# A change to a kernel

A Trainium2 kernel in Tile for eight cores. Each change is traced through the code before it is run; then its result is given, and at the end why.

## The inputs

From the reference program:

~~~python
D_MODEL = 2048
BATCH = 1
SEQ = 1024
DEPTH = 1
MIX_WIDTH = D_MODEL
DA_HEADS = 8
DA_HEAD_DIM = 64
DA_WIDTH = DA_HEADS * 2 * DA_HEAD_DIM
GDN_HEADS = 8
GDN_HEAD_DIM = 128
GDN_WIDTH = GDN_HEADS * GDN_HEAD_DIM
CONV_K = 4
GDN_CHUNK = 64
Q_BLOCK = 128
REL_BUCKETS = 32
REL_MAX_DIST = 128
RMS_EPS = 1e-6
NEG_INF = -1e30
IN_COLS = 4 * DA_WIDTH + 4 * GDN_WIDTH + 2 * GDN_HEADS
kernel_name = "hymba_diffattn_gdn_hybrid"
_drawn_inputs = setup_float32
def setup_float32(seed: int = 0) -> dict:
    key = jax.random.key(0)
    ks = jax.random.split(key, 16)
    f32 = jnp.float32
    x = jax.random.normal(ks[0], (BATCH, SEQ, D_MODEL), f32)
    norm_w = 1.0 + 0.02 * jax.random.normal(ks[1], (DEPTH, D_MODEL), f32)
    w_in = jax.random.normal(ks[2], (DEPTH, D_MODEL, IN_COLS), f32) * (D_MODEL ** -0.5)
    w_out = jax.random.normal(ks[3], (DEPTH, MIX_WIDTH, D_MODEL), f32) * (MIX_WIDTH ** -0.5)
    lambda_q1 = 0.1 * jax.random.normal(ks[4], (DEPTH, DA_HEAD_DIM), f32)
    lambda_k1 = 0.1 * jax.random.normal(ks[5], (DEPTH, DA_HEAD_DIM), f32)
    lambda_q2 = 0.1 * jax.random.normal(ks[6], (DEPTH, DA_HEAD_DIM), f32)
    lambda_k2 = 0.1 * jax.random.normal(ks[7], (DEPTH, DA_HEAD_DIM), f32)
    da_subln_w = 1.0 + 0.02 * jax.random.normal(ks[8], (DEPTH, 2 * DA_HEAD_DIM), f32)
    rel_bias = 0.5 * jax.random.normal(ks[9], (REL_BUCKETS, DA_HEADS), f32)
    conv_w = jax.random.normal(ks[10], (DEPTH, CONV_K, 3 * GDN_WIDTH), f32) * (CONV_K ** -0.5)
    a_log = jnp.log(jax.random.uniform(ks[11], (DEPTH, GDN_HEADS), f32, 1.0, 16.0))
    dt_bias = 0.1 * jax.random.normal(ks[12], (DEPTH, GDN_HEADS), f32)
    gdn_norm_w = 1.0 + 0.02 * jax.random.normal(ks[13], (DEPTH, GDN_HEAD_DIM), f32)
    final_norm_w = 1.0 + 0.02 * jax.random.normal(ks[14], (D_MODEL,), f32)
    return {"x": x, "norm_w": norm_w, "w_in": w_in, "w_out": w_out,
            "lambda_q1": lambda_q1, "lambda_k1": lambda_k1, "lambda_q2": lambda_q2, "lambda_k2": lambda_k2,
            "da_subln_w": da_subln_w, "rel_bias": rel_bias, "conv_w": conv_w, "a_log": a_log,
            "dt_bias": dt_bias, "gdn_norm_w": gdn_norm_w, "final_norm_w": final_norm_w}
def setup_float32(seed=0):
    import zlib
    import numpy as np
    out = dict(_drawn_inputs(seed))
    spreads = {}
    factors = {'norm_w': 3.085,
     'lambda_k1': 5.876,
     'lambda_q2': 6.25,
     'da_subln_w': 8.0,
     'dt_bias': 8.0,
     'gdn_norm_w': 8.0,
     'final_norm_w': 2.785}
    for name, (base, spread) in spreads.items():
        noise = np.random.default_rng([zlib.crc32(name.encode()), seed]).standard_normal(out[name].shape)
        drawn = base * np.exp(spread * noise) if base else spread * noise
        out[name] = __import__('jax').numpy.asarray(drawn.astype(out[name].dtype))
    for name, factor in factors.items():
        out[name] = (out[name] * factor).astype(out[name].dtype)
    return out
def setup_inputs():
    return {k: jnp.asarray(v).astype(jnp.bfloat16) for k, v in setup_float32(0).items()}
~~~

## The kernel

This version passes the check below.

~~~python
import math
import numpy as np
import ml_dtypes
import concourse.bass as bass
import concourse.tile as tile
from concourse import mybir
BF = mybir.dt.bfloat16
F32 = mybir.dt.float32
ALU = mybir.AluOpType
ACT = mybir.ActivationFunctionType
AX = mybir.AxisListType
T = 1024
D = 2048
KT = 16
NB = 8
EPS = 1e-6
LAMBDA_INIT = 0.8 - 0.6 * math.exp(-0.3 * 0)
CORES = ("core_a", "core_b", "hbm")
GROUPS = [list(range(8))]
NXP = 4
PIECES = [(0, 1), (2, 3), (4, 5), (6,), (7,)]
MASKED = -1e30
def input_shard_spec():
    return {
        "w_out": (None, None, CORES),
        "rel_bias": (None, CORES),
        "a_log": (None, CORES),
        "dt_bias": (None, CORES),
        "final_norm_w": (CORES,),
    }
def _bucket(n):
    n = np.maximum(n, 0)
    large = 16 + (np.log(np.maximum(n, 16).astype(np.float32) / np.float32(16)) / np.float32(math.log(128 / 16)) * np.float32(16)).astype(np.int32)
    large = np.minimum(large, 31)
    return np.where(n < 16, n, large)
def _consts():
    p = np.arange(128)
    ident = np.eye(128, dtype=np.float32)
    upper = (p[:, None] <= p[None, :]).astype(np.float32)
    masks = [((p[:, None] // 16 == p[None, :] // 16) & (p[:, None] > p[None, :]))]
    for b in (16, 32, 64):
        masks.append((p[:, None] // (2 * b) == p[None, :] // (2 * b)) & (p[:, None] // b > p[None, :] // b))
    causal = np.where(p[:, None] >= p[None, :], 0.0, MASKED)
    place = np.zeros((128, 2, 192), np.float32)
    place[p, p // 64, 64 + p % 64] = 1.0
    place = place.reshape(128, 384)
    f = np.concatenate([ident, np.ones((128, 128)), upper, causal], axis=1).astype(np.float32)
    b = np.concatenate([ident, np.ones((128, 128)), place, ident[::-1]] + [m for m in masks] + [m.T for m in masks], axis=1).astype(ml_dtypes.bfloat16)
    m = np.arange(1152)
    dist = 1023 - m
    oh = np.zeros((33, 1152), np.float32)
    bk = _bucket(dist)
    ok = dist >= 0
    oh[bk[ok], m[ok]] = 1.0
    oh[32, m[~ok]] = 1.0
    return f, b, oh.astype(ml_dtypes.bfloat16)
def kernel(tc, ins, outs):
    nc = tc.nc
    x = ins["x"][0, :, :]
    w_in = ins["w_in"][0, :, :]
    w_out = ins["w_out"][0, :, :]
    out = outs[0][0, :, :]
    cf_np, cb_np, oh_np = _consts()
    cf_d = nc.inline_tensor(cf_np, name="cf_const")
    cb_d = nc.inline_tensor(cb_np, name="cb_const")
    oh_d = nc.inline_tensor(oh_np, name="oh_const")
    rb_d = nc.dram_tensor("rb_scratch", [1, 1152], BF)
    pid = nc.partition_id()
    import contextlib
    es = contextlib.ExitStack()
    with es:
        const = es.enter_context(tc.sbuf_pool(name="const", bufs=1))
        big = es.enter_context(tc.sbuf_pool(name="big", bufs=1))
        wk = es.enter_context(tc.sbuf_pool(name="wk", bufs=2))
        psum = es.enter_context(tc.psum_pool(name="psum", bufs=2))
        ees = contextlib.ExitStack()
        early = ees.enter_context(tc.sbuf_pool(name="early", bufs=1))
        wv = w_in[:, 0:8192].rearrange("(k p) (s c) -> p k s c", p=128, s=8)
        wg = early.tile([128, KT, 3, 128], BF, name="wg")
        wqk = big.tile([128, KT, 2, 128], BF, name="wqk", tag="wqk")
        wx = big.tile([128, KT, 3, 128], BF, name="wx")
        wab = early.tile([128, KT, 16], BF, name="wab")
        xg0 = [big.tile([128, 8, 4, 64], BF, name=f"xg0{j}", tag=f"xg0{j}") for j in range(NXP)]
        xg1 = [big.tile([128, 8, 8, 64], BF, name=f"xg1{j}") for j in range(2)]
        xo = early.tile([128, D], BF, name="xo")
        xTo = early.tile([128, 2, KT, 64], BF, name="xTo")
        def xsl(kt, h, r0, r1):
            if h:
                return xg1[kt // 8][:, r0:r1, kt % 8, :]
            return xg0[kt // 4][:, r0:r1, kt % 4, :]
        def xrhs(kt, h):
            return xsl(kt, h, 0, 8)
        def wsec(dst, s0, s1, d0, k0, k1):
            for s in range(s0, s1):
                nc.sync.dma_start(out=dst[:, k0:k1, d0 + s - s0, :], in_=wv[:, k0:k1, s, bass.ds(pid * 128, 128)])
        cb = const.tile([128, 11 * 128 + 384], BF, name="cb")
        ident = cb[:, 0:128]
        onesb = cb[:, 128:256]
        place = cb[:, 256:640].rearrange("p (h c) -> p h c", h=2)
        flip = cb[:, 640:768]
        masks = [cb[:, 768 + i * 128:896 + i * 128] for i in range(4)]
        masksT = [cb[:, 1280 + i * 128:1408 + i * 128] for i in range(4)]
        cf = const.tile([128, 512], F32, name="cf")
        identf, onesf, upperf, causal = (cf[:, i * 128:(i + 1) * 128] for i in range(4))
        vrow = const.tile([32, 128], BF, name="vrow")
        nc.vector.memset(vrow[:], 0.0)
        for h in range(2):
            nc.sync.dma_start(out=xo[h * 64:(h + 1) * 64, :], in_=x[bass.ds(pid * 64 + h * 512, 64), :])
        nc.scalar.dma_start(out=cb[:, 0:128], in_=cb_d[:, 0:128])
        nc.scalar.dma_start(out=vrow[0:16, :], in_=ins["norm_w"][0, :].rearrange("(k p) -> k p", p=128))
        wsec(wg, 4, 7, 0, 0, 4)
        nc.scalar.dma_start(out=wab[:], in_=w_in[:, 8192:8208].rearrange("(k p) c -> p k c", p=128))
        nc.scalar.dma_start(out=vrow[16:28, :], in_=ins["conv_w"][0, :, :].rearrange("j (s c) -> (j s) c", c=1024)[:, bass.ds(pid * 128, 128)])
        nc.scalar.dma_start(out=vrow[28:29, :], in_=ins["da_subln_w"][:, :])
        nc.scalar.dma_start(out=vrow[29:30, :], in_=ins["gdn_norm_w"][:, :])
        ad = const.tile([128, 2], BF, name="ad")
        nc.scalar.dma_start(out=ad[:, 0:1], in_=ins["a_log"][:, :].to_broadcast([128, 1]))
        nc.scalar.dma_start(out=ad[:, 1:2], in_=ins["dt_bias"][:, :].to_broadcast([128, 1]))
        neghalf = const.tile([128, 16], F32, name="neghalf")
        nc.gpsimd.memset(neghalf[:], -0.5)
        sqo = big.tile([128, KT, 2, 128], BF, name="sqo", tag="wqk")
        rown = const.tile([128, 4], F32, name="rown")
        nc.scalar.activation(sqo[:, 0:8, :, :].rearrange("p a b c -> p (a b c)"), xo[:], ACT.Square, accum_out=rown[:, 0:1])
        nc.gpsimd.tensor_scalar(rown[:, 1:2], rown[:, 0:1], 1.0 / D, EPS, ALU.mult, ALU.add)
        nc.gpsimd.tensor_tensor(rown[:, 2:3], rown[:, 1:2], neghalf[:, 0:1], ALU.pow)
        wsec(wg, 4, 7, 0, 4, 8)
        nc.sync.dma_start(out=cb[:, 128:640], in_=cb_d[:, 128:640])
        nc.sync.dma_start(out=cf[:, 0:256], in_=cf_d[:, 0:256])
        wsec(wg, 4, 7, 0, 8, 12)
        wsec(wg, 4, 7, 0, 12, 16)
        nc.sync.dma_start(out=cf[:, 256:], in_=cf_d[:, 256:])
        nc.sync.dma_start(out=cb[:, 640:], in_=cb_d[:, 640:])
        lamv = const.tile([128, 4, 64], BF, name="lamv")
        for i, n in enumerate(("lambda_q1", "lambda_k1", "lambda_q2", "lambda_k2")):
            nc.sync.dma_start(out=lamv[:, i, :], in_=ins[n][0:1, :].to_broadcast([128, 64]))
        fw = const.tile([128, 256], BF, name="fw")
        nc.sync.dma_start(out=fw[:], in_=ins["final_norm_w"][:].unsqueeze(0).to_broadcast([128, 256]))
        rbt = const.tile([33, 1], BF, name="rbt")
        nc.vector.memset(rbt[:], MASKED)
        nc.sync.dma_start(out=rbt[0:32, :], in_=ins["rel_bias"][:, :])
        oht = early.tile([33, 1152], BF, name="oht")
        nc.sync.dma_start(out=oht[:], in_=oh_d[:, :])
        pe_order = tc.manual_schedule(engines={mybir.EngineType.PE})
        pe_order.__enter__()
        vt = const.tile([128, 32], F32, name="vt")
        vt_ps = psum.tile([128, 16], BF, name="vt_ps", tag="sc")
        nc.tensor.transpose(vt_ps[:], vrow[0:16, :], ident[0:16, 0:16])
        nc.vector.tensor_copy(vt[:, 0:16], vt_ps[:])
        arecv = const.tile([128, 8, 6], BF, name="arecv")
        asend = const.tile([128, 8, 6], BF, name="asend")
        def own(k0):
            tp = psum.tile([128, 4, 128], BF, name="tpo", tag="sc")
            for k in range(4):
                nc.tensor.transpose(tp[:, k, :], xo[:, (k0 + k) * 128:(k0 + k + 1) * 128], ident)
            nc.vector.tensor_tensor(xTo[:, :, k0:k0 + 4, :], tp[:].rearrange("p k (h t) -> p h k t", h=2), vt[:, k0:k0 + 4].unsqueeze(1).unsqueeze(3).to_broadcast([128, 2, 4, 64]), ALU.mult)
        acc = [[None] * 3, [None] * 3]
        def p1(h, s, kt):
            if kt == 0:
                acc[h][s] = psum.tile([128, 512], F32, name="acc", tag="gd1" if (h, s) in ((0, 2), (1, 1)) else "pj")
            nc.tensor.matmul(acc[h][s][:].rearrange("p (a b) -> p a b", b=64), lhsT=wg[:, kt, s, :], rhs=xrhs(kt, h), start=kt == 0, stop=kt == KT - 1)
        with tc.collective(replica_groups=GROUPS, shared_outs=[t[:] for t in xg0 + xg1] + [arecv[:]], sems=NXP + 3) as cc:
            for j in range(NXP):
                own(4 * j)
                inc = cc.remote_dma_broadcast_einops(xg0[j][:], xTo[:, 0, 4 * j:4 * j + 4, :], remote_sem=cc.sems[j], repeat="R p k t -> S p R k t")
                cc.wait_inc(cc.sems[j], inc, acquire=[xg0[j][:]])
            vt_ps2 = psum.tile([128, 32], BF, name="vt_ps2", tag="sc")
            nc.tensor.transpose(vt_ps2[:], vrow[:], ident[0:32, 0:32])
            nc.vector.tensor_copy(vt[:, 16:32], vt_ps2[:, 16:32])
            nc.vector.tensor_scalar(vt[:, 28:29], vt[:, 28:29], 1.0 - LAMBDA_INIT, None, ALU.mult)
            abo_ps = psum.tile([128, 16], F32, name="abo_ps", tag="gd0")
            for kt in range(KT):
                for h in range(2):
                    nc.tensor.matmul(abo_ps[h * 64:h * 64 + 64, :], lhsT=xTo[:, h, kt, :], rhs=wab[:, kt, :], start=kt == 0, stop=kt == KT - 1)
            abo = const.tile([128, 8, 3], F32, name="abo")
            nc.vector.tensor_scalar(abo[:, :, 0:2], abo_ps[:].rearrange("p (j h) -> p h j", j=2), rown[:, 2:3], None, ALU.mult)
            nc.vector.tensor_copy(abo[:, :, 2:3], rown[:, 2:3].unsqueeze(1).to_broadcast([128, 8, 1]))
            nc.vector.tensor_copy(asend[:, :, 0:3], abo[:])
            nc.vector.tensor_tensor(asend[:, :, 3:6], abo[:], asend[:, :, 0:3], ALU.subtract)
            dgw = [[None] * 4 for _ in range(3)]
            for s in (1, 0, 2):
                for j in range(4):
                    d = early.tile([128, 128], BF, name=f"dgw{s}{j}")
                    nc.vector.tensor_scalar(d[:], ident, vt[:, 16 + 3 * j + s:17 + 3 * j + s], None, ALU.mult)
                    dgw[s][j] = d
            inc = cc.remote_dma_broadcast_einops(arecv[:], asend[:], remote_sem=cc.sems[NXP], rearrange="R p S f -> S p R f")
            cc.wait_inc(cc.sems[NXP], inc, acquire=[arecv[:]])
            for j in range(2):
                inc = cc.remote_dma_broadcast_einops(xg1[j][:], xTo[:, 1, 8 * j:8 * j + 8, :], remote_sem=cc.sems[NXP + 1 + j], repeat="R p k t -> S p R k t")
                cc.wait_inc(cc.sems[NXP + 1 + j], inc, acquire=[xg1[j][:]])
        for w, n in ((wqk, 2), (wx, 3)):
            for i in range(n):
                nc.vector.tensor_copy(w[:, 0, i, 0:1], arecv[:, 0, 0:1])
        wsec(wqk, 0, 2, 0, 0, KT)
        wsec(wx, 2, 4, 0, 0, KT)
        wsec(wx, 7, 8, 2, 0, KT)
        for kt in range(KT - 2):
            for s in range(3):
                p1(0, s, kt)
        rstd_bc = big.tile([128, T], F32, name="rstd_bc")
        def rstd_row(h):
            rb_ps = psum.tile([128, 512], F32, name="rb_ps", tag="gd0")
            for l in range(2):
                dg = early.tile([128, 8, 64], BF, name="dg", bufs=2)
                nc.vector.tensor_tensor(dg[:], place[:, h, 64:128].unsqueeze(1).to_broadcast([128, 8, 64]), arecv[:, :, 2 + 3 * l:3 + 3 * l].to_broadcast([128, 8, 64]), ALU.mult)
                nc.tensor.matmul(rb_ps[:].rearrange("p (r i) -> p r i", r=8), lhsT=onesb, rhs=dg[:], start=l == 0, stop=l == 1)
            nc.scalar.copy(rstd_bc[:, h * 512:(h + 1) * 512], rb_ps[:])
        rstd_row(0)
        sel = psum.tile([128, 2, 4, 6], F32, name="sel", tag="sc")
        for h in range(2):
            nc.tensor.matmul(sel[:, h, :, :], lhsT=place[:, h, 64:192], rhs=arecv[:, 0::2, :], start=True, stop=False)
            nc.tensor.matmul(sel[:, h, :, :], lhsT=place[:, h, 0:128], rhs=arecv[:, 1::2, :], start=False, stop=True)
        abr = const.tile([128, NB, 6], F32, name="abr")
        nc.vector.tensor_copy(abr[:], sel[:].rearrange("p h b f -> p (h b) f"))
        nc.vector.tensor_tensor(abr[:, :, 0:3], abr[:, :, 0:3], abr[:, :, 3:6], ALU.add)
        ab = abr[:, :, 0:2]
        rstd = const.tile([128, NB], F32, name="rstd")
        nc.vector.tensor_copy(rstd[:], abr[:, :, 2])
        ea = const.tile([128, 1], F32, name="ea")
        dtb = const.tile([128, 1], F32, name="dtb")
        nc.vector.tensor_copy(dtb[:], ad[:, 1:2])
        beta = const.tile([128, NB], F32, name="beta")
        sp = const.tile([128, 4, NB], F32, name="sp")
        gdec = const.tile([128, NB], F32, name="gdec")
        nc.scalar.activation(ea[:], ad[:, 0:1], ACT.Exp)
        nc.scalar.activation(beta[:], ab[:, :, 0], ACT.Exp, scale=-1.0)
        nc.vector.tensor_scalar(beta[:], beta[:], 1.0, None, ALU.add)
        nc.vector.reciprocal(beta[:], beta[:])
        nc.vector.tensor_scalar(sp[:, 0, :], ab[:, :, 1], dtb[:], None, ALU.add)
        nc.vector.tensor_scalar(sp[:, 1, :], sp[:, 0, :], 0.0, None, ALU.max)
        nc.scalar.activation(sp[:, 2, :], sp[:, 0, :], ACT.Abs)
        nc.scalar.activation(sp[:, 2, :], sp[:, 2, :], ACT.Exp, scale=-1.0)
        nc.scalar.activation(sp[:, 3, :], sp[:, 2, :], ACT.Ln, bias=1.0)
        nc.vector.tensor_tensor(gdec[:], sp[:, 1, :], sp[:, 3, :], ALU.add)
        nc.vector.tensor_scalar(gdec[:], gdec[:], ea[:], -1.0, ALU.mult, ALU.mult)
        nbeta = const.tile([128, NB], F32, name="nbeta")
        nc.vector.tensor_scalar(nbeta[:], beta[:], -1.0, None, ALU.mult)
        hbeta = const.tile([128, NB], F32, name="hbeta")
        nc.vector.tensor_scalar(hbeta[:], beta[:], 0.5, None, ALU.mult)
        gcol = const.tile([128, NB], F32, name="gcol")
        def bc4(col, n=4):
            return col.unsqueeze(2).to_broadcast([128, n, 128])
        glast = const.tile([128, NB], F32, name="glast")
        Dm, Dn, eG = [], [], []
        def decay_sums():
            gc_ps = psum.tile([128, NB], F32, name="gc_ps", tag="sc")
            nc.tensor.matmul(gc_ps[:], lhsT=upperf, rhs=gdec[:], start=True, stop=True)
            nc.vector.tensor_copy(gcol[:], gc_ps[:])
        def decay(h):
            hs = slice(h * 4, h * 4 + 4)
            gr_ps = psum.tile([128, 4, 128], F32, name="gr_ps", tag="sc")
            gu = early.tile([128, 4, 128], F32, name="gu", bufs=1)
            nc.vector.tensor_tensor(gu[:], upperf.unsqueeze(1).to_broadcast([128, 4, 128]), bc4(gdec[:, hs]), ALU.mult)
            nc.tensor.matmul(gr_ps[:], lhsT=onesf, rhs=gu[:], start=True, stop=True)
            nc.vector.tensor_copy(glast[:, hs], gr_ps[:, :, 127])
            md = early.tile([128, 4, 128], F32, name="md", bufs=2)
            nc.vector.tensor_tensor(md[:], causal.unsqueeze(1).to_broadcast([128, 4, 128]), gr_ps[:], ALU.subtract)
            Dh = big.tile([128, 4, 128], BF, name=f"Dm{h}")
            Nh = big.tile([128, 4, 128], BF, name=f"Dn{h}")
            eh = big.tile([128, 4, 128], BF, name=f"eG{h}")
            nc.scalar.activation(eh[:], gr_ps[:], ACT.Exp)
            for c in range(4):
                nc.scalar.activation(Dh[:, c, :], md[:, c, :], ACT.Exp, bias=gcol[:, h * 4 + c:h * 4 + c + 1])
            nc.vector.tensor_tensor(Nh[:], Dh[:], bc4(nbeta[:, hs]), ALU.mult)
            Dm.append(Dh)
            Dn.append(Nh)
            eG.append(eh)
        pre = [early.tile([128, T + 3], BF, name=f"pre{s}") for s in range(3)]
        for s in range(3):
            nc.gpsimd.memset(pre[s][:, 0:3], 0.0)
        G = [{}, {}]
        def conv(g, fill):
            d = G[g]
            tag = f"gd{g}"
            for s in (1, 0, 2):
                nc.vector.tensor_tensor(pre[s][:, 3 + g * 512:3 + (g + 1) * 512], acc[g][s][:], rstd_bc[:, g * 512:(g + 1) * 512], ALU.mult)
            us = d["us"] = {}
            for s in (1, 0, 2):
                ps = psum.tile([128, 512], F32, name="cv", tag=tag)
                for j in range(4):
                    nc.tensor.matmul(ps[:], lhsT=dgw[s][j][:], rhs=pre[s][:, j + g * 512:j + (g + 1) * 512], start=j == 0, stop=j == 3)
                th = early.tile([128, 512], F32, name="cth", bufs=2)
                nc.scalar.activation(th[:], ps[:], ACT.Tanh, scale=0.5)
                u = early.tile([128, 4, 128], BF, name=f"u{s}", bufs=1 if s == 2 else 2)
                nc.vector.scalar_tensor_tensor(u[:].rearrange("p a b -> p (a b)"), th[:], 1.0, ps[:], ALU.add, ALU.mult)
                fill(s)
                us[s] = u
        for kt in range(KT - 2, KT):
            for s in range(3):
                p1(0, s, kt)
        for kt in range(8):
            p1(1, 1, kt)
        rest = list(range(8, KT))
        def fill(s):
            if s == 0:
                decay_sums()
                decay(0)
            if s == 2:
                p1(1, 1, rest.pop(0))
                p1(1, 1, rest.pop(0))
                decay(1)
        conv(0, fill)
        for kt in rest:
            p1(1, 1, kt)
        rstd_row(1)
        pe_order.__exit__(None, None, None)
        expg = const.tile([128, NB], F32, name="expg")
        egl = const.tile([128, NB], F32, name="egl")
        kdf = const.tile([128, NB], F32, name="kdf")
        bge = const.tile([128, NB], F32, name="bge")
        nc.scalar.activation(expg[:], gcol[:], ACT.Exp)
        nc.scalar.activation(egl[:], glast[:], ACT.Exp)
        nc.vector.tensor_tensor(kdf[:], glast[:], gcol[:], ALU.subtract)
        nc.scalar.activation(kdf[:], kdf[:], ACT.Exp)
        nc.vector.tensor_tensor(bge[:], beta[:], expg[:], ALU.mult)
        def prep(g):
            d = G[g]
            tag = f"gd{g}"
            gs = slice(g * 4, g * 4 + 4)
            us = d["us"]
            st_ps = psum.tile([128, 2, 4], F32, name="st_ps", tag=tag)
            for i, s in enumerate((1, 0)):
                sq = early.tile([128, 4, 128], BF, name="sq")
                nc.scalar.activation(sq[:], us[s][:], ACT.Square)
                for c in range(4):
                    nc.tensor.matmul(st_ps[:, i, c:c + 1], lhsT=sq[:, c, :], rhs=onesb[:, 0:1], start=True, stop=True)
            rqk = const.tile([128, 2, 4], F32, name=f"rqk{g}")
            nc.vector.tensor_scalar(rqk[:, 0, :], st_ps[:, 0, :], 4.0 * EPS, None, ALU.add)
            nc.vector.tensor_scalar(rqk[:, 1, :], st_ps[:, 1, :], 128.0, 512.0 * EPS, ALU.mult, ALU.add)
            for i in range(2):
                nc.gpsimd.tensor_tensor(rqk[:, i, :], rqk[:, i, :], neghalf[:, 0:4], ALU.pow)
            tok = {}
            for nm, s, sc in (("k", 1, rqk[:, 0, :]), ("q", 0, rqk[:, 1, :]), ("v", 2, hbeta[:, gs])):
                tp = psum.tile([128, 4, 128], BF, name="tpk", tag=tag)
                for c in range(4):
                    nc.tensor.transpose(tp[:, c, :], us[s][:, c, :], ident)
                o = big.tile([128, 4, 128], BF, name=f"tok_{nm}{g}")
                nc.vector.tensor_tensor(o[:], tp[:], bc4(sc), ALU.mult)
                tok[nm] = o
                if nm != "v":
                    tp = psum.tile([128, 4, 128], BF, name="tph", tag=tag)
                    for c in range(4):
                        nc.tensor.transpose(tp[:, c, :], o[:, c, :], ident)
                    o2 = big.tile([128, 4, 128], BF, name=f"hT_{nm}{g}")
                    nc.scalar.copy(o2[:], tp[:])
                    tok[nm + "T"] = o2
            d["khT"], d["qhT"], d["vb"] = tok["kT"], tok["qT"], tok["v"]
            d["kbg"] = big.tile([128, 4, 128], BF, name=f"kbg{g}")
            nc.gpsimd.tensor_tensor(d["kbg"][:], tok["k"][:], bc4(bge[:, gs]), ALU.mult)
            d["kdec"] = tok["k"]
            nc.gpsimd.tensor_tensor(tok["k"][:], tok["k"][:], bc4(kdf[:, gs]), ALU.mult)
            d["qgT"] = eG[g]
            nc.gpsimd.tensor_tensor(eG[g][:], tok["qT"][:], eG[g][:], ALU.mult)
        def invert(g):
            d = G[g]
            tag = f"gd{g}"
            khT, qhT, kbg = d["khT"], d["qhT"], d["kbg"]
            YT = d["YT"] = big.tile([128, 4, 128], BF, name=f"YT{g}", tag=f"tok_q{g}")
            nwT = d["nwT"] = big.tile([128, 4, 128], BF, name=f"nwT{g}", tag=f"hT_k{g}")
            qkT = d["qkT"] = big.tile([128, 4, 128], BF, name=f"qkT{g}")
            pool = early if g == 0 else wk
            def gp(dt=F32):
                return psum.tile([128, 4, 128], dt, name="gp", tag=tag)
            def st(nm):
                if nm in ("N1T", "N2T", "N3T"):
                    return pool.tile([128, 4, 128], BF, name=nm, bufs=1)
                return pool.tile([128, 4, 128], BF, name="st", bufs=8)
            def mm4(lhs, rhs, dt=F32):
                ps = gp(dt)
                for c in range(4):
                    nc.tensor.matmul(ps[:, c, :], lhsT=lhs[:, c, :], rhs=rhs[:, c, :], start=True, stop=True)
                return ps
            def tr4(a):
                ps = gp(BF)
                for c in range(4):
                    nc.tensor.transpose(ps[:, c, :], a[:, c, :], ident)
                return ps
            def ev(nm, ps, eng):
                o = st(nm)
                if eng == "a":
                    nc.scalar.copy(o[:], ps[:])
                else:
                    nc.vector.tensor_copy(o[:], ps[:])
                return o
            def evadd(nm, ps, a):
                o = st(nm)
                nc.vector.tensor_tensor(o[:], ps[:], a[:], ALU.add)
                return o
            def mask(nm, a, m, eng):
                o = st(nm)
                eng.tensor_tensor(o[:], a[:], m.unsqueeze(1).to_broadcast([128, 4, 128]), ALU.mult)
                return o
            kk = mm4(khT, khT)
            N = st("N")
            nc.vector.tensor_tensor(N[:], kk[:], Dn[g][:], ALU.mult)
            nt_ps = tr4(N)
            NT = ev("NT", nt_ps, "a")
            N0T = mask("N0T", NT, masksT[0], nc.vector)
            N0 = mask("N0", N, masks[0], nc.vector)
            NlT = [None] + [mask(f"N{l}T", NT, masksT[l], nc.gpsimd if l == 3 else nc.vector) for l in (1, 2, 3)]
            idb = ident.unsqueeze(1).to_broadcast([128, 4, 128])
            Y = st("Y0")
            nc.vector.tensor_tensor(Y[:], N0T[:], idb, ALU.add)
            P, PT = N0, N0T
            for lv in range(3):
                P2 = ev("P", mm4(PT, P), "a")
                if lv < 2:
                    P2T = ev("PT", mm4(P, PT), "v")
                    PT = P2T
                P = P2
                Y = evadd("Y", mm4(P, Y), Y)
            X = ev("X", tr4(Y), "a")
            for l in (1, 2, 3):
                C = ev("C", mm4(NlT[l], X), "a")
                if l < 3:
                    Xn = evadd("Xn", mm4(Y, C), X)
                    Y = evadd("Y", mm4(C, Y), Y)
                    X = Xn
                else:
                    ps = mm4(C, Y)
                    nc.vector.tensor_tensor(YT[:], ps[:], Y[:], ALU.add)
            nc.scalar.mul(nwT[:], mm4(kbg, YT)[:], -1.0)
            qk = mm4(qhT, khT)
            qkm = st("qkm")
            nc.vector.tensor_tensor(qkm[:], qk[:], Dm[g][:], ALU.mult)
            nc.scalar.copy(qkT[:], tr4(qkm)[:])
        state = {}
        oraw = [wk.tile([128, 4, 128], F32, name=f"oraw{h}", bufs=1) for h in range(2)]
        def chain(b):
            d, c = G[b // 4], b % 4
            tag = "gd0"
            S, Sb = state.get("S"), state.get("Sb")
            vn_ps = psum.tile([128, 128], F32, name="vn_ps", tag=tag)
            nc.tensor.matmul(vn_ps[:], lhsT=d["YT"][:, c, :], rhs=d["vb"][:, c, :], start=True, stop=b == 0)
            if b:
                nc.tensor.matmul(vn_ps[:], lhsT=d["nwT"][:, c, :], rhs=Sb[:], start=False, stop=True)
            vn = wk.tile([128, 128], BF, name="vn")
            nc.vector.tensor_copy(vn[:], vn_ps[:])
            if b < NB - 1:
                kv = psum.tile([128, 128], F32, name="kv", tag=tag)
                nc.tensor.matmul(kv[:], lhsT=d["kdec"][:, c, :], rhs=vn[:], start=True, stop=True)
                Sbn = wk.tile([128, 128], BF, name="Sb")
                Sn = wk.tile([128, 128], F32, name="S")
                if b:
                    nc.vector.scalar_tensor_tensor(Sbn[:], S[:], egl[:, b:b + 1], kv[:], ALU.mult, ALU.add)
                    nc.vector.scalar_tensor_tensor(Sn[:], S[:], egl[:, b:b + 1], kv[:], ALU.mult, ALU.add)
                else:
                    nc.vector.tensor_copy(Sbn[:], kv[:])
                    nc.vector.tensor_copy(Sn[:], kv[:])
                state["S"], state["Sb"] = Sn, Sbn
            og_ps = psum.tile([128, 128], F32, name="og_ps", tag=tag)
            if b:
                nc.tensor.matmul(og_ps[:], lhsT=d["qgT"][:, c, :], rhs=Sb[:], start=True, stop=False)
            nc.tensor.matmul(og_ps[:], lhsT=d["qkT"][:, c, :], rhs=vn[:], start=b == 0, stop=True)
            nc.scalar.copy(oraw[b // 4][:, c, :], og_ps[:])
        prep(0)
        invert(0)
        for s in (0, 2):
            for kt in range(KT):
                p1(1, s, kt)
        conv(1, lambda s: None)
        prep(1)
        for b in range(4):
            chain(b)
        invert(1)
        lam = const.tile([128, 4], F32, name="lam")
        nc.vector.tensor_copy(lam[:, 0:2], gcol[:, 0:2])
        lj = early.tile([128, 64], F32, name="lj")
        for i in range(2):
            nc.vector.tensor_tensor_reduce(lj[:], lamv[:, 2 * i, :], lamv[:, 2 * i + 1, :], 1.0, 0.0, ALU.mult, ALU.add, lam[:, i:i + 1])
        nc.scalar.activation(lam[:, 0:2], lam[:, 0:2], ACT.Exp)
        nc.vector.tensor_tensor(lam[:, 2:3], lam[:, 1:2], lam[:, 0:1], ALU.subtract)
        nc.vector.tensor_scalar(lam[:, 2:3], lam[:, 2:3], -LAMBDA_INIT, None, ALU.add)
        rbrow = early.tile([1, 1152], BF, name="rbrow")
        for c in range(3):
            rps = psum.tile([1, 384], F32, name="rps", tag="sc")
            nc.tensor.matmul(rps[:], lhsT=rbt[:], rhs=oht[:, c * 384:(c + 1) * 384], start=True, stop=True)
            nc.scalar.copy(rbrow[:, c * 384:(c + 1) * 384], rps[:])
        nc.sync.dma_start(out=rb_d[:, :], in_=rbrow[:])
        biast = big.tile([128, T], BF, name="biast")
        src = rb_d[:, :]
        biasr = early.tile([128, T], BF, name="biasr")
        nc.sync.dma_start(out=biasr[:], in_=bass.AP(src.tensor, 0, [[1, 128], [1, T]]))
        for h in range(2):
            fps = psum.tile([128, 512], F32, name="fps", tag="sc")
            nc.tensor.matmul(fps[:], lhsT=flip, rhs=biasr[:, h * 512:(h + 1) * 512], start=True, stop=True)
            nc.scalar.copy(biast[:, h * 512:(h + 1) * 512], fps[:])
        qT = big.tile([128, T], BF, name="qT")
        kTt = big.tile([128, T], BF, name="kTt")
        def run(gen):
            for _ in gen:
                pass
        def project_qk(h):
            for s, dst in ((0, qT), (1, kTt)):
                ps = psum.tile([128, 512], F32, name="pqk", tag="pj")
                for kt in range(KT):
                    nc.tensor.matmul(ps[:].rearrange("p (a b) -> p a b", b=64), lhsT=wqk[:, kt, s, :], rhs=xrhs(kt, h), start=kt == 0, stop=kt == KT - 1)
                    if kt < KT - 1:
                        yield 0.26
                if s == 0:
                    nc.vector.scalar_tensor_tensor(dst[:, h * 512:(h + 1) * 512], ps[:], 0.125, rstd_bc[:, h * 512:(h + 1) * 512], ALU.mult, ALU.mult)
                else:
                    nc.vector.tensor_tensor(dst[:, h * 512:(h + 1) * 512], ps[:], rstd_bc[:, h * 512:(h + 1) * 512], ALU.mult)
                yield 0.26
        for b in range(4, NB):
            chain(b)
        vda, gz = [None] * 2, [[None] * 2, [None] * 2]
        pending, deferred = [], []
        def v_tokens(h, vT):
            tp = psum.tile([128, 4, 128], BF, name="vtp", tag="gd1" if h else "pj")
            for c in range(4):
                nc.tensor.transpose(tp[:, c, :], vT[:, c * 128:(c + 1) * 128], ident)
            vda[h] = big.tile([128, 4, 128], BF, name=f"vda{h}")
            nc.vector.tensor_tensor(vda[h][:], tp[:], bc4(rstd[:, h * 4:h * 4 + 4]), ALU.mult)
        def project(h, sections=(0, 1, 2)):
            hs = slice(h * 512, h * 512 + 512)
            vT = None
            for s in sections:
                ps = psum.tile([128, 512], F32, name="pvz", tag="pj")
                for kt in range(KT):
                    nc.tensor.matmul(ps[:].rearrange("p (a b) -> p a b", b=64), lhsT=wx[:, kt, s, :], rhs=xrhs(kt, h), start=kt == 0, stop=kt == KT - 1)
                    if kt < KT - 1:
                        yield 0.26
                    if vT is not None and kt == 3:
                        v_tokens(h, vT)
                        vT = None
                        yield 0.27
                if s == 0:
                    vT = wk.tile([128, 512], BF, name="vT", bufs=1)
                    nc.scalar.copy(vT[:], ps[:])
                    if s == sections[-1]:
                        pending.append((h, vT))
                else:
                    xh = wk.tile([128, 512], F32, name="xh", bufs=1)
                    nc.vector.scalar_tensor_tensor(xh[:], ps[:], 0.5, rstd_bc[:, hs], ALU.mult, ALU.mult)
                    th = wk.tile([128, 512], F32, name="th", bufs=1)
                    nc.scalar.activation(th[:], xh[:], ACT.Tanh)
                    gz[s - 1][h] = big.tile([128, 512], BF, name=f"gz{s}{h}")
                    g = gz[s - 1][h]
                    if h == 0:
                        nc.vector.scalar_tensor_tensor(g[:], th[:], 1.0, xh[:], ALU.add, ALU.mult)
                    else:
                        deferred.append(lambda g=g, th=th, xh=xh: nc.vector.scalar_tensor_tensor(g[:], th[:], 1.0, xh[:], ALU.add, ALU.mult))
                yield 0.26
        gdn_ogs = [None] * 2
        def gdn_norm(h):
            s1 = wk.tile([128, 8], F32, name="gdn_s")
            jk = wk.tile([128, 128], BF, name="jk")
            for c in range(4):
                nc.scalar.activation(jk[:], oraw[h][:, c, :], ACT.Square, accum_out=s1[:, c:c + 1])
            nc.gpsimd.tensor_scalar(s1[:, 0:4], s1[:, 0:4], 1.0 / 128, EPS, ALU.mult, ALU.add)
            nc.gpsimd.tensor_tensor(s1[:, 4:8], s1[:, 0:4], neghalf[:, 0:4], ALU.pow)
            gdn_ogs[h] = s1
        def gdn_scale(h):
            s1 = gdn_ogs[h]
            ogs = wk.tile([128, 4, 128], BF, name=f"gdn_ogs{h}", bufs=1)
            for c in range(4):
                nc.scalar.activation(ogs[:, c, :], oraw[h][:, c, :], ACT.Copy, scale=s1[:, 4 + c:5 + c])
            gdn_ogs[h] = ogs
        def gdn_out(h):
            ogs = gdn_ogs[h]
            tp = psum.tile([128, 4, 128], BF, name="gtp", tag="gd0" if h else "gd1")
            for c in range(4):
                nc.tensor.transpose(tp[:, c, :], ogs[:, c, :], ident)
            mine = late.tile([128, 512], BF, name="mineg", bufs=1)
            nc.vector.scalar_tensor_tensor(mine[:], tp[:].rearrange("p c t -> p (c t)"), vt[:, 29:30], gz[1][h][:], ALU.mult, ALU.mult)
            return mine
        st = [{} for _ in range(NB)]
        def a_scores(b, m):
            n = (b + 1) * 128
            d = st[b].setdefault(m, {})
            sb = d["sb"] = wk.tile([128, T], F32, name="sb")
            mx = d["mx"] = wk.tile([128, 4], F32, name="mx", bufs=4)
            pieces = [(c0, min(c0 + 512, n)) for c0 in range(0, n, 512)]
            d["last"] = len(pieces) - 1
            for pi, (c0, c1) in enumerate(pieces):
                sps = psum.tile([128, 512], F32, name="sps", tag="gd0" if m and b > 2 else "sc")
                nc.tensor.matmul(sps[:, 0:c1 - c0], lhsT=qT[m * 64:(m + 1) * 64, b * 128:(b + 1) * 128], rhs=kTt[m * 64:(m + 1) * 64, c0:c1], start=True, stop=True)
                off = T - n
                nc.vector.tensor_tensor_reduce(sb[:, c0:c1], sps[:, 0:c1 - c0], biast[:, off + c0:off + c1], -1.0, 3e38 if pi == 0 else mx[:, 0:1], ALU.add, ALU.min, mx[:, pi:pi + 1])
        def a_exp(b, m):
            n = (b + 1) * 128
            d = st[b][m]
            mx, last = d["mx"], d["last"]
            pt = d["pt"] = late.tile([128, T], BF, name=f"pt{m}")
            nc.scalar.activation(pt[:, 0:n], d["sb"][:, 0:n], ACT.Exp, scale=-1.0, bias=mx[:, last:last + 1], accum_out=mx[:, 2:3])
        def a_dg(b, m):
            d = st[b][m]
            mx = d["mx"]
            nc.vector.reciprocal(mx[:, 3:4], mx[:, 2:3])
            dgb = d["dg"] = wk.tile([128, 128], BF, name=f"dgb{m}")
            if m == 0:
                nc.vector.tensor_scalar(dgb[:], ident, mx[:, 3:4], None, ALU.mult)
            else:
                nc.vector.tensor_scalar(dgb[:], ident, mx[:, 3:4], lam[:, 2:3], ALU.mult, ALU.mult)
        def a_ap(b):
            at = st[b]["at"] = late.tile([128, T], BF, name="at", bufs=1)
            for c0 in range(0, b + 1, 4):
                c1 = min(c0 + 4, b + 1)
                aps = psum.tile([128, 512], F32, name="aps", tag="gd1")
                for c in range(c0, c1):
                    for m in range(2):
                        nc.tensor.matmul(aps[:, (c - c0) * 128:(c - c0 + 1) * 128], lhsT=st[b][m]["pt"][:, c * 128:(c + 1) * 128], rhs=st[b][m]["dg"][:], start=m == 0, stop=m == 1)
                nc.scalar.copy(at[:, c0 * 128:c1 * 128], aps[:, 0:(c1 - c0) * 128])
        def a_av(b):
            at = st[b]["at"]
            o_ps = psum.tile([128, 128], F32, name="o_ps", tag="gd1")
            for c in range(b + 1):
                nc.tensor.matmul(o_ps[:], lhsT=at[:, c * 128:(c + 1) * 128], rhs=vda[c // 4][:, c % 4, :], start=c == 0, stop=c == b)
            oda = st[b]["oda"] = wk.tile([128, 128], F32, name="oda")
            s1 = st[b]["s1"] = wk.tile([128, 4], F32, name="eps_s")
            jk = wk.tile([128, 128], BF, name="jk")
            nc.scalar.copy(oda[:], o_ps[:])
            nc.scalar.activation(jk[:], oda[:], ACT.Square, accum_out=s1[:, 0:1])
            nc.gpsimd.tensor_scalar(s1[:, 0:1], s1[:, 0:1], 1.0 / 128, EPS, ALU.mult, ALU.add)
            nc.gpsimd.tensor_tensor(s1[:, 1:2], s1[:, 0:1], neghalf[:, 0:1], ALU.pow)
        def a_ogs(b):
            ogs = st[b]["ogs"] = wk.tile([128, 128], BF, name="ogs")
            nc.scalar.activation(ogs[:], st[b]["oda"][:], ACT.Copy, scale=st[b]["s1"][:, 1:2])
        run(project_qk(0))
        run(project(0))
        gdn_norm(0)
        gdn_scale(0)
        ees.close()
        late = es.enter_context(tc.sbuf_pool(name="late", bufs=2, reuse_waits="tile"))
        gathg = [late.tile([128, 8, 512], BF, name=f"gathg{i}", bufs=1) for i in range(2)]
        gathd = [big.tile([128, 8, 256], BF, name=f"gathd{i}", tag=f"xg0{i + 2}") if i < 2 else late.tile([128, 8, len(p) * 128], BF, name=f"gathd{i}", bufs=1) for i, p in enumerate(PIECES)]
        yall = [late.tile([128, 8, len(p) * 258], BF, name=f"yall{i}", bufs=1) for i, p in enumerate(PIECES)]
        xv = x.rearrange("(b p) d -> p b d", p=128)
        ET = mybir.EngineType
        order = tc.manual_schedule(engines={ET.PE, ET.DVE, ET.Activation, ET.Pool})
        with tc.collective(replica_groups=GROUPS, shared_outs=[t[:] for t in gathg + gathd + yall], sems=2 + 2 * len(PIECES)) as cc:
            order.__enter__()
            nsem = [0]
            wo = []
            xres = late.tile([128, NB, 256], BF, name="xres", bufs=1)
            nc.sync.dma_start(out=xres[:], in_=xv[:, :, bass.ds(pid * 256, 256)])
            for j in range(2):
                wo.append(big.tile([128, 8, 2, 128], BF, name=f"wo{j}", tag=f"xg0{j}"))
                nc.sync.dma_start(out=wo[j][:].rearrange("p k a c -> p k (a c)"), in_=w_out[j * 1024:(j + 1) * 1024, :].rearrange("(k p) c -> p k c", p=128))
            def send(dst, src, pat):
                sem = cc.sems[nsem[0]]
                nsem[0] += 1
                inc = cc.remote_dma_broadcast_einops(dst, src, remote_sem=sem, repeat=pat)
                cc.wait_inc(sem, inc, acquire=[dst])
            ops = {}
            def part(i, which, tag, start):
                for bb, blk in enumerate(PIECES[i]):
                    if start:
                        ops[blk] = psum.tile([128, 256], F32, name="ops", tag=tag)
                        nc.tensor.matmul(ops[blk][:], lhsT=ident, rhs=xres[:, blk, :], start=True, stop=False)
                        yield 0.13
                    src, c0 = (gathg[blk // 4], (blk % 4) * 128) if which else (gathd[i], bb * 128)
                    for r_ in range(8):
                        nc.tensor.matmul(ops[blk][:], lhsT=src[:, r_, c0:c0 + 128], rhs=wo[which][:, r_, :, :].rearrange("p a c -> p (a c)"), start=False, stop=not start and r_ == 7)
                        yield 0.13
            def outproj(i, tag="pj"):
                first = 1 if i < 2 else 0
                yield from part(i, first, tag, True)
                yield from project_out(i, 1 - first)
            def project_out(i, which):
                blocks = PIECES[i]
                yield from part(i, which, None, False)
                ysend = late.tile([128, 2 * 258], BF, name="ysend")
                n = len(blocks)
                yf = late.tile([128, 2], F32, name="yf")
                for bb, blk in enumerate(blocks):
                    yj = wk.tile([128, 256], BF, name="yj")
                    nc.scalar.activation(yj[:], ops[blk][:], ACT.Square, accum_out=yf[:, bb:bb + 1])
                    nc.vector.tensor_tensor(ysend[:, bb * 256:(bb + 1) * 256], ops[blk][:], fw[:], ALU.mult)
                yl = ysend[:, n * 256:]
                nc.vector.tensor_copy(yl[:, 0:n], yf[:, 0:n])
                nc.vector.tensor_tensor(yl[:, n:2 * n], yf[:, 0:n], yl[:, 0:n], ALU.subtract)
                send(yall[i][:], ysend[:, 0:n * 258], "R p f -> S p R f")
                yield 0.0
            def finish(i):
                blocks = PIECES[i]
                n = len(blocks)
                fs = wk.tile([128, 2, 2], F32, name="fs")
                for bb in range(n):
                    nc.vector.tensor_reduce(fs[:, 0, bb:bb + 1], yall[i][:, :, n * 256 + bb::n], axis=AX.XY, op=ALU.add)
                nc.vector.tensor_scalar(fs[:, 0, 0:n], fs[:, 0, 0:n], 1.0 / D, EPS, ALU.mult, ALU.add)
                nc.gpsimd.tensor_tensor(fs[:, 1, 0:n], fs[:, 0, 0:n], neghalf[:, 0:n], ALU.pow)
                for bb, blk in enumerate(blocks):
                    ot = yall[i][:, :, bb * 256:(bb + 1) * 256]
                    nc.vector.tensor_scalar(ot, ot, fs[:, 1, bb:bb + 1], None, ALU.mult)
                    nc.sync.dma_start(out=out[blk * 128:(blk + 1) * 128, :].rearrange("p (r c) -> p r c", r=8), in_=ot)
            where = {b: (i, p.index(b)) for i, p in enumerate(PIECES) for b in p}
            mines = {}
            def a_tp(b):
                i, off = where[b]
                if off == 0:
                    mines[i] = late.tile([128, 256], BF, name="mine")
                tp = psum.tile([128, 128], BF, name="otp", tag="gd1")
                nc.tensor.transpose(tp[:], st[b]["ogs"][:], ident)
                nc.vector.scalar_tensor_tensor(mines[i][:, off * 128:off * 128 + 128], tp[:], vt[:, 28:29], gz[0][b // 4][:, (b % 4) * 128:(b % 4 + 1) * 128], ALU.mult, ALU.mult)
                if b == PIECES[i][-1]:
                    send(gathd[i][:], mines[i][:, 0:len(PIECES[i]) * 128], "R p f -> S p R f")
            queue = []
            def fill(us):
                while queue and us > 0.05:
                    c = next(queue[0], None)
                    if c is None:
                        queue.pop(0)
                    else:
                        us -= c
            def drain():
                fill(1e9)
            def defer():
                while deferred:
                    deferred.pop(0)()
            def gdn_send():
                defer()
                send(gathg[1][:], gdn_out(1)[:], "R p f -> S p R f")
                yield 0.26
            def slot(b, fa, fb, fc, fd, tps=None, mid=()):
                more = b + 1 < NB
                if b > 0:
                    a_ogs(b - 1)
                if more:
                    a_scores(b + 1, 0)
                    a_exp(b + 1, 0)
                fill(fa)
                if pending:
                    v_tokens(*pending.pop())
                defer()
                for t in ([b - 1] if b > 0 else []) if tps is None else tps:
                    a_tp(t)
                if more:
                    a_scores(b + 1, 1)
                fill(fb)
                a_ap(b)
                for p in mid:
                    p()
                if more:
                    a_exp(b + 1, 1)
                    a_dg(b + 1, 0)
                fill(fc)
                a_av(b)
                if more:
                    a_dg(b + 1, 1)
                fill(fd)
            queue += [project_qk(1), project(1, (0,)), outproj(0)]
            for m in range(2):
                a_scores(0, m)
            for m in range(2):
                a_exp(0, m)
            fill(0.6)
            for m in range(2):
                a_dg(0, m)
            slot(0, 0.5, 0.8, 1.0, 0.8)
            send(gathg[0][:], gdn_out(0)[:], "R p f -> S p R f")
            slot(1, 0.5, 1.0, 1.0, 0.8)
            slot(2, 0.5, 1.2, 1.0, 0.8)
            slot(3, 1.2, 1.0, 1.2, 0.8)
            slot(4, 1.2, 0.8, 1.2, 0.8)
            drain()
            queue += [project(1, (1,)), project(1, (2,)), gdn_send(), outproj(1)]
            slot(5, 1.2, 0.8, 1.2, 1.0, tps=[], mid=[lambda: gdn_norm(1)])
            slot(6, 1.2, 0.8, 1.2, 0.8, tps=[4, 5], mid=[lambda: finish(0), lambda: gdn_scale(1)])
            slot(7, 1.2, 0.8, 1.5, 1.5)
            a_ogs(7)
            drain()
            a_tp(7)
            run(outproj(2))
            finish(1)
            run(outproj(3))
            run(outproj(4))
            for i in range(2, 5):
                finish(i)
            order.__exit__(None, None, None)
~~~

## The check

Each version is built for the chip and then run in the instruction-level simulator with its race detector on. The run must end, and the outputs must be finite and agree with the reference within bounds. A version can fail by a data race, a semaphore race, a deadlock, NaN or inf, wrong values, a read of memory that it has not written, or a refusal by the build. The simulator fills memory that was never written with NaN and refuses most reads of bytes that still belong to an earlier tile. Tile gives a tile its slot at its first write; tiles of one tag take their slots in the order in which the code first writes them, while other ready work may be reordered; a deadlock over slots is found when the kernel is built.

## Change 1, to the kernel above

~~~diff
--- before.py
+++ after.py
@@ -708,10 +708,12 @@
             def defer():
                 while deferred:
                     deferred.pop(0)()
-            def gdn_send():
-                defer()
-                send(gathg[1][:], gdn_out(1)[:], "R p f -> S p R f")
-                yield 0.26
+            def gate_and_send():
+                for i, c in enumerate(project(1, (1,))):
+                    yield c
+                    if i == 4:
+                        defer()
+                        send(gathg[1][:], gdn_out(1)[:], "R p f -> S p R f")
             def slot(b, fa, fb, fc, fd, tps=None, mid=()):
                 more = b + 1 < NB
                 if b > 0:
@@ -752,16 +754,17 @@
             slot(1, 0.5, 1.0, 1.0, 0.8)
             slot(2, 0.5, 1.2, 1.0, 0.8)
             slot(3, 1.2, 1.0, 1.2, 0.8)
-            slot(4, 1.2, 0.8, 1.2, 0.8)
+            slot(4, 1.2, 0.8, 1.2, 0.8, mid=[lambda: gdn_norm(1)])
             drain()
-            queue += [project(1, (1,)), project(1, (2,)), gdn_send(), outproj(1)]
-            slot(5, 1.2, 0.8, 1.2, 1.0, tps=[], mid=[lambda: gdn_norm(1)])
-            slot(6, 1.2, 0.8, 1.2, 0.8, tps=[4, 5], mid=[lambda: finish(0), lambda: gdn_scale(1)])
-            slot(7, 1.2, 0.8, 1.5, 1.5)
+            queue += [project(1, (2,)), gate_and_send(), outproj(1), outproj(2)]
+            slot(5, 1.5, 1.2, 1.5, 1.5, tps=[], mid=[lambda: gdn_scale(1)])
+            slot(6, 1.5, 1.2, 1.5, 1.5, tps=[])
+            for b in (4, 5):
+                a_tp(b)
+            slot(7, 1.5, 1.2, 1.5, 1.5, mid=[lambda: finish(0)])
             a_ogs(7)
             drain()
             a_tp(7)
-            run(outproj(2))
             finish(1)
             run(outproj(3))
             run(outproj(4))
~~~

### Trace

1. The diff, in order.
   - `gdn_send` is replaced by `gate_and_send`. It wraps `project(1, (1,))` and runs `defer()` and the `gathg[1]` send once, keyed on `i == 4`. It touches `pj` and `gd0` PSUM, `xh`, `th`, `gz11`, `mineg`, and one semaphore.
   - Slot 4 gains `gdn_norm(1)` in `mid`: `oraw[1]`, `gdn_s`, `jk`.
   - The queue becomes `project(1, (2,))`, `gate_and_send()`, `outproj(1)`, `outproj(2)`.
   - Slot 5 has larger budgets and `gdn_scale(1)`. Slot 6 has `tps=[]` and no `mid`; `a_tp(4)` and `a_tp(5)` follow it. Slot 7 gets `finish(0)`.
   - `run(outproj(2))` is removed from the tail.

2. Are the inputs of `gdn_norm(1)` ready in slot 4? `oraw[1]` is filled by `chain(b)` for b = 4..7, emitted before the manual order opens. `gdn_s` takes its second of two buffers. `jk` is an ordinary rotating scratch tile. `gdn_ogs[1]` then holds `s1`, and slot 5's `mid` turns it into the scaled tile after `a_ap(5)`. This closes.

3. How many steps does each `fill` take? `project` with one non-V section yields 15 times inside the loop (`if kt < KT - 1`) and once at the end, so 16 yields of 0.26. The loop condition is `us > 0.05`. For 1.5: 1.24, 0.98, 0.72, 0.46, 0.20, -0.06, which is 6 steps. For 1.2: 0.94, 0.68, 0.42, 0.16, -0.10, which is 5 steps. An exhausted generator is popped free of charge. `drain()` before slot 5 empties the queue, so counting starts at zero.

4. Slot 5: `fa` takes steps 1–6 of `project(1, (2,))`, `fb` 7–11, and `fc` 12–16 plus gate step 1 (i = 0). `fd` takes gate steps 2–7 (i = 1..6). At step 16 the section-2 body allocates `gz[1][1]` and appends its write to `deferred`.

5. Is `gz[1][1]` written before `gdn_out(1)` reads it? In `gate_and_send` the `yield c` precedes `if i == 4`, so the body runs on resumption, during gate step 6, in `fd` of slot 5. `defer()` runs first there and emits `g[:] = (th + 1) * xh` for `gz[1][1]`; then `gdn_out(1)` reads it. `gdn_scale(1)` came before `fc`. The suspicion closes on `defer()` preceding `send(...)`.

6. `xh` and `th` have `bufs=1`. Section 1 rewrites them at gate step 16, after the deferred reader emitted in gate step 6. The reader precedes the new writer in program order, so no slot cycle arises here.

7. Where is the deferred write of `gz[0][1]` emitted? Section 1 with h = 1 runs `gz[s - 1][h] = big.tile(...)`, binding `gz[0][1]` (name `gz11`), and then only appends the lambda to `deferred`. The tile has no other writer. The append happens in gate step 16.

8. Slot 6 by hand:
   - `fill(fa)` with 1.5 takes gate steps 8–13.
   - `defer()` follows at once; `deferred` was emptied in gate step 6 and step 16 has not run, so it emits nothing.
   - `tps=[]`, so no `a_tp`.
   - `fill(fb)` with 1.2 takes gate steps 14, 15 and 16, leaving 0.42. The lambda for `gz[0][1]` is appended here, after this slot's only `defer()`. The gate pops, and `outproj(1)` takes three steps of 0.13.
   - `fc` and `fd` advance only `outproj(1)`, which has 2·9 + 2·8 matmul yields. About 12 steps each bring it to 27 of 34. Neither `part` nor `project_out` calls `defer()`.

9. Does any `defer()` lie between that append and the moved reads? After slot 6 come `for b in (4, 5): a_tp(b)`. The remaining calls are the one inside `gate_and_send`, guarded by `i == 4` and already passed, and the one in slot 7 after `fill(fa)`. Both lie outside the interval, so the question stays open.

10. `a_tp(4)` emits `scalar_tensor_tensor(mines[2][:, 0:128], tp, vt[:, 28:29], gz[0][1][:, 0:128], ...)`, and `a_tp(5)` reads columns 128:256. At that point `gz[0][1]` is a Python tile with no write emitted. Its sole write comes in slot 7, after these reads, and both are DVE instructions under `tc.manual_schedule`, which covers DVE, so emission order stands. Dependency tracking sees the write as following the read and cannot move it ahead. A tile takes its slot at its first write, so these reads address bytes never written by it: a read of unwritten or foreign memory.

11. Comparison with the passing order: `project(1, (1,))` came first there. Slot 5 budgets 1.2, 0.8, 1.2, 1.0 give 5 + 3 + 5 + 4 = 17 steps, so the section-1 append lay inside slot 5. Slot 6's `defer()` then preceded `a_tp(4)`. The swapped section order breaks exactly this.

12. Remaining places.
    - `outproj(2)` reads `gathd[2]`, sent in `a_tp(5)` before slot 7. The queue reaches it only after `outproj(1)`'s last 7 steps, in slot 7, so the send precedes it in text.
    - `ops` on `pj` uses two slots per piece; piece 1's accumulations end before piece 2's begin.
    - Semaphores: 2 GDN sends, 5 `gathd` and 5 `yall` sends, 12 in all, matching `2 + 2 * len(PIECES)`.
    - `ogs` holds blocks 4 and 5 in two buffers, both read before slot 7's `a_ogs(6)`.
    - `finish(0)` in slot 7 follows `outproj(0)`, which ends in slot 4.
    None of these adds a fault.

13. Weighing: the read of `gz[0][1]` before its write is fixed by emission order, hence certain on every schedule. The forecast is a refusal for a read of memory never written. NaN spreading from the fill is a second-best description, and a build complaint about the slotless tile is possible but is not shown by the printed lines.

Verdict before the run: it reads memory that it has not written, or goes out of bounds (chance of passing: 4 in 100).

### Result

The version read memory that it had not written, or went out of bounds.

~~~text
concourse.bass_interp.WorkerFailure: Worker process crashed during simulation: 5 (exit code 1)
Worker 5 raised RuntimeError: Attempt to read data for sbuf tensor gz11_1827 (id: 330) accessed memory that's uninitialized
~~~

## Trying a fix

Steps 7 to 10 found this: `gz11_1827`, the uninitialized SBUF tensor (id 330) on worker 5, is `gz[0][1]`, read by `a_tp(4)` while its write sits in `deferred`. `defer()` must run after gate step 16 and before that read, hence directly ahead of the moved loop.

~~~diff
--- before.py
+++ after.py
@@ -760,4 +760,5 @@
             slot(5, 1.5, 1.2, 1.5, 1.5, tps=[], mid=[lambda: gdn_scale(1)])
             slot(6, 1.5, 1.2, 1.5, 1.5, tps=[])
+            defer()
             for b in (4, 5):
                 a_tp(b)
~~~

Gate step 16 falls in slot 6's second fill, so the added `defer()` emits the gate before blocks 4 to 7 read it. `xh` and `th` still hold section 1's values, and no tile or semaphore is added. Piece 2 is sent before `outproj(2)` is resumed. What remains is a hidden fault in the moved sends, `finish(0)` or the PSUM slots; none shows in the printed order. Chance of passing: 90 in 100.

The patched version passed the check.

The run confirms the cause and the forecast: the added `defer()` cures the fault in the simulator, and the patched version was not run on a chip. It adds no wait beyond the one that the gate's readers need, and it keeps the new queue, the moved sends and `outproj(2)` in the queue. `mid=[defer]` in slot 6 would also precede the reads, but it was not run.

## Why change 1 failed

The rule comes from the code: a deferred write exists only once `defer()` runs, and the manual schedule covers DVE, so emission order stands. Before the change, section 1 ran first and slot 6's `defer()` preceded `tps=[4, 5]`.

The fault is not only the simulator's: the Trainium skill's PSUM page calls the VectorE queue strict FIFO, so on a chip too the read would come before the write and take whatever bytes the tile's memory held.

The trace in hindsight. The trace's forecast was right. Steps 8 to 10 decided it, and they hold: the append falls in slot 6's `fill(fb)`, after that slot's only `defer()`, and no call lies before `a_tp(4)`. The recount gives the same numbers: 6 steps for 1.5, 5 for 1.2, 16 yields per section, 27 of 34 for `outproj(1)`, 17 steps in the old slot 5, 12 semaphores. Step 9 wrongly leaves its question open: its own list of calls shows that no `defer()` lies between the append and the reads, and the message bears this out. The patched version passed with the same queue and `outproj(2)` in it, which supports step 12's clean checks in the simulator only.

To carry over. When a change reorders generators that append writes to a deferred list, or moves their readers, count the steps to each append and confirm that a flush lies between it and the first read.
